# A change to a kernel

A Trainium2 kernel in Tile. Each change is traced through the code before it is run; then its result is given, and at the end why.

## The inputs

From the reference program:

~~~python
D_MODEL = 1024
BATCH = 1
SEQ = 1024
DEPTH = 1
PLE_DIM = 256
LN_EPS = 1e-5
DEEPNORM_ALPHA = (2 * DEPTH) ** 0.25
DEEPNORM_BETA = (8 * DEPTH) ** -0.25
GM_CHUNK = 128
GM_GROUPS = 8
GM_WIDTH = D_MODEL
GM_GROUP_DIM = GM_WIDTH // GM_GROUPS
SSD_INNER = 2 * D_MODEL
SSD_HEAD_DIM = 64
SSD_HEADS = SSD_INNER // SSD_HEAD_DIM
SSD_GROUPS = 8
SSD_HEADS_PER_GROUP = SSD_HEADS // SSD_GROUPS
SSD_STATE = 128
SSD_CONV = 4
SSD_CHUNK = 128
SSD_CONV_DIM = SSD_INNER + 2 * SSD_GROUPS * SSD_STATE
PEER_HEADS = 8
PEER_NKEYS = 128
PEER_EXPERTS = PEER_NKEYS * PEER_NKEYS
PEER_DKEY = 256
PEER_HALF = PEER_DKEY // 2
PEER_TOPK = 16
PEER_TOKEN_BLOCK = 128
N_BRANCHES = 2
IN_COLS = 2 * GM_WIDTH + SSD_INNER + SSD_CONV_DIM + SSD_HEADS + N_BRANCHES * D_MODEL
kernel_name = 'hybrid_gmlp_ssd_peer_block'
_first_inputs = setup_inputs
_narrow_inputs = setup_inputs
~~~

The reference program's inputs, by name, type and shape:

~~~text
x: float32 [1, 1024, 1024]
p: float32 [1, 1, 1024, 256]
w_in: float32 [1, 1024, 10272]
b_gate: float32 [1, 2048]
gm_ln_g: float32 [1, 1024]
gm_ln_b: float32 [1, 1024]
gm_w_s: float32 [1, 8, 128, 128]
gm_b_s: float32 [1, 8, 128]
gm_w_out: float32 [1, 1024, 1024]
ssd_conv_w: float32 [1, 4, 4096]
ssd_conv_b: float32 [1, 4096]
ssd_dt_bias: float32 [1, 32]
ssd_a_log: float32 [1, 32]
ssd_d: float32 [1, 32]
ssd_norm_w: float32 [1, 2048]
ssd_w_out: float32 [1, 2048, 1024]
w_o: float32 [1, 1024, 1024]
ln1_g: float32 [1, 1024]
ln1_b: float32 [1, 1024]
peer_w_q: float32 [1, 1024, 2048]
peer_k1: float32 [1, 8, 128, 128]
peer_k2: float32 [1, 8, 128, 128]
peer_u: float32 [1, 16384, 1024]
peer_v: float32 [1, 16384, 1024]
ple_w_proj: float32 [1, 256, 1024]
ple_w_gate: float32 [1, 1024, 1024]
ple_b_gate: float32 [1, 1024]
ln2_g: float32 [1, 1024]
ln2_b: float32 [1, 1024]
~~~

## The kernel

This version passes the check below. Parts that the changes do not touch are left out, as marked.

~~~python
import math
from contextlib import ExitStack
import concourse.bass as bass
import concourse.tile as tile
from concourse import mybir
from concourse._compat import with_exitstack
F32 = mybir.dt.float32
F32R = mybir.dt.float32r
I32 = mybir.dt.int32
U32 = mybir.dt.uint32
BF16 = mybir.dt.bfloat16
AF = mybir.ActivationFunctionType
OP = mybir.AluOpType
PSUM = bass.MemoryType.PSUM
DRAM = bass.MemoryType.DRAM
D = 1024
S = 1024
KD = D // 128
# ... lines 19 to 25 stand in the diff
TOPK = 16
OFF = [sum(TOPK // (a + 1) for a in range(n)) for n in range(TOPK + 1)]
PAIRS = HEADS * TOPK
O1_ACT = 1
LAG = 6
QLAG = 4
TOGETHER = 2000
NOSYNC = mybir.DependencyInfo(mybir.DependencyClass.NoSync, mybir.DependencyReason.DATA)
RING = 12
PARTS = 2
# ... lines 36 to 42 stand in the diff
SIDE = (0.82, 0.78, 0.80, 0.66, 0.78)
ALPHA = 2 ** 0.25
EPS = 1e-5
def chain(gens):
    for g in gens:
        yield from g
def take(g, n):
    for _ in range(n):
# ... lines 51 to 61 left out
def rows(ap, off, n, parts=128, stride=0):
    return bass.AP(tensor=ap.tensor, offset=ap.offset + off, ap=[[stride, parts], [1, n]])
@with_exitstack
def block_kernel(ctx, tc, a, out):
    nc = tc.nc
    V, A, PE, DMA, POOL = nc.vector, nc.scalar, nc.tensor, nc.sync, nc.gpsimd
    cst = ctx.enter_context(tc.tile_pool(name="cst", bufs=1))
    dram = ctx.enter_context(tc.tile_pool(name="dram", bufs=1, space=DRAM))
    ring = ctx.enter_context(tc.tile_pool(name="ring", bufs=RING))
    peer = ctx.enter_context(tc.tile_pool(name="peer", bufs=1))
    wp = ctx.enter_context(tc.tile_pool(name="wp", bufs=2))
    psv = ctx.enter_context(tc.tile_pool(name="psv", bufs=1, space=PSUM))
    ident = cst.tile([128, 128], F32, name="ident")
    tri = cst.tile([128, 128], F32, name="tri")
    ones = cst.tile([128, 128], F32, name="ones")
# ... lines 77 to 83 left out
    V.memset(ones, 1.0)
    V.memset(eps, EPS)
    POOL.affine_select(out=tri, in_=ones, pattern=[[1, 128]], compare_op=OP.is_ge, fill=0.0,
                       base=0, channel_multiplier=-1)
    POOL.affine_select(out=ident, in_=tri, pattern=[[-1, 128]], compare_op=OP.is_ge, fill=0.0,
# ... lines 89 to 91 left out
    def load(name, shape, src=None):
        t = cst.tile(shape, F32, name="c_" + name)
        DMA.dma_start(t, a[name] if src is None else src)
        return t
    hist = cst.tile([128, 32, 3], F32, name="hist")
    with tc.high_priority(offset=-CST):
# ... lines 98 to 101 left out
        gmb = load("gmb", [128, 8])
        dcol = load("dcol", [128, 16])
        normw = load("normw", [128, 16])
        dtb = load("dt_bias", [128, NCOL], rows(a["dt_bias"], 0, NCOL))
        alog = load("a_log", [128, NCOL], rows(a["a_log"], 0, NCOL))
        nega = cst.tile([128, NCOL], F32, name="nega")
        A.activation(nega, alog, AF.Exp)
        V.tensor_scalar_mul(nega, nega, -1.0)
    users = []
    def split(hi, lo, src):
# ... lines 112 to 120 stand in the diff
            A.copy(hi, raw)
            V.tensor_sub(lo, raw, hi.bitcast(F32))
        return hi, lo
    def mm3(p, lhs, rhs, start, stop, skip=False):
        (lh, ll), (rh, rl) = lhs, rhs
        PE.matmul(p, lhsT=lh, rhs=rh, start=start, stop=False, skip_group_check=skip)
        PE.matmul(p, lhsT=lh, rhs=rl, start=False, stop=False, skip_group_check=skip)
        PE.matmul(p, lhsT=ll, rhs=rh, start=False, stop=stop, skip_group_check=skip)
    def channel_major(src, xh, xl):
        hi, lo = weights(src, KD, 128)
        p = ps["mm"].tile([128, xh.shape[2]], F32, name="mm")
        for k in range(KD):
            mm3(p, (hi[:, k], lo[:, k]), (xh[:, k], xl[:, k]), k == 0, k == KD - 1)
        return p
    def token_major(src, xh, xl, nk=KD):
        nb = xh.shape[2] // 128
        pp = [ps["mm"].tile([128, min(2, nb - c), 256], F32, name="mm") for c in range(0, nb, 2)]
        for kk in range(0, nk, 4):
            n = min(4, nk)
            hi, lo = weights(src[kk // 4], n, 256)
            for c in range(nb):
                for k in range(n):
                    t = slice(c * 128, c * 128 + 128)
                    mm3(pp[c // 2][:, c % 2, :], (xh[:, kk + k, t], xl[:, kk + k, t]),
                        (hi[:, k], lo[:, k]), kk + k == 0 and c % 2 == 0, kk + k == nk - 1, True)
        return [(slice(2 * i, 2 * i + p.shape[1]), p) for i, p in enumerate(pp)]
    def rstd_of(var, n, pool):
        sd = pool.tile([128, n], F32, name="sd", tag="sd", bufs=2)
        A.activation(sd, var, AF.Sqrt, bias=eps)
        V.reciprocal(sd, sd)
        return sd
    def normalize(x, st, pool):
# ... lines 153 to 156 left out
        V.scalar_tensor_tensor(nm, mv[:, 0:1], -1.0, rs, op0=OP.mult, op1=OP.mult)
        A.activation(x, x, AF.Identity, scale=rs, bias=nm)
    ps, ps_es, phase, tk_, selects = {}, [None], [0], [None], []
    x1_d, base_d, vi_d, idx_t, idxT_t, gate_t, sel_t, s_d, g_d, state_d = [{} for _ in range(10)]
    tokens = {}
    def prepare(gi):
        T = GROUPS[gi][0] * 128
        t0 = 128 * sum(g[0] for g in GROUPS[:gi])
        where = ("left", "right")[gi % 2]
        es = ExitStack()
# ... lines 167 to 177 stand in the diff
        T = NB * 128
        unit = UNIT * NB / 4
        t0 = 128 * sum(g[0] for g in GROUPS[:gi])
        side_, other = ("left", "right")[::1 if gi % 2 == 0 else -1]
        if gi == 0:
            prepare(0)
        es, xp, xh, xl = tokens.pop(gi)
        ps_es[0] = ExitStack()
        psm = ps["mm"] = ps_es[0].enter_context(tc.tile_pool(name="psm", bufs=4, space=PSUM))
        pst = ps["mt"] = ps_es[0].enter_context(tc.tile_pool(name="pst", bufs=2, space=PSUM))
        phase[0] = 0
        tk_es = ExitStack()
        if selects:
            tk_[0] = tk_es.enter_context(tc.tile_pool(name="tk", bufs=1, side=other))
        previous = chain(list(selects))
        selects.clear()
        def beside(n=BESIDE):
            for _ in range(n):
# ... lines 196 to 206 stand in the diff
                for cc, p in token_major(a["w_v"][u], xh, xl):
                    A.activation(v[:, cc, u * 256:u * 256 + 256], p, AF.Gelu_apprx_tanh)
                for c in range(NB):
# ... lines 210 to 290 stand in the diff
                split(gh[:, g], gl[:, g], mixf)
                beside()
                yield 1.2 * unit
            m0 = []
            for j in range(8):
                pg = channel_major(a["w_g"][j], xh, xl)
                sg = gb.tile([128, T], F32, name="sg", tag="t1", bufs=3)
                A.activation(sg, pg, AF.Sigmoid, bias=bgate[:, j:j + 1])
                py = channel_major(a["gm_w_out"][j], gh, gl)
                V.tensor_mul(sg, sg, py)
                m0.append(dram.tile([128, T], F32, name=f"m0_{gi}_{j}"))
                DMA.dma_start(m0[j], sg)
# ... lines 303 to 310 left out
        yp = sc.enter_context(tc.tile_pool(name="yp", bufs=1, side=side_))
        yfh = yp.tile([128, 8, T], F32R, name="yfh")
        yfl = yp.tile([128, 8, T], F32R, name="yfl")
        rrow = yp.tile([128, T], F32, name="rrow")
        with tc.tile_pool(name="sa", bufs=1, side=side_) as sa, tc.tile_pool(name="sb", bufs=2, side=side_) as sb:
            def conv(p, u, name):
                xin = sb.tile([128, T + 3], F32, name="xin")
                if gi > 0:
                    V.tensor_copy(xin[:, :3], hist[:, u, :])
                else:
                    V.memset(xin[:, :3], 0.0)
# ... lines 322 to 328 stand in the diff
                                           op0=OP.mult, op1=OP.add)
                A.activation(xc, xc, AF.Silu)
                return xc
            bT, cT, xs, zs, arows, btok, cbm = [{} for _ in range(7)]
            def make_bc(g):
                bT[g] = conv(channel_major(a["w_xbc"][16 + g], xh, xl), 16 + g, "bT")
                yield unit
                cT[g] = conv(channel_major(a["w_xbc"][24 + g], xh, xl), 24 + g, "cT")
                yield unit
            def make_x(j):
                arows[j] = sb.tile([128, 2, T], F32, name="arow_t")
                DMA.dma_start(arows[j], bass.AP(tensor=arow.tensor, offset=arow.offset + 2 * j * T,
                                                ap=[[0, 128], [T, 2], [1, T]]))
                xs[j] = conv(channel_major(a["w_xbc"][j], xh, xl), j, "xs")
                yield unit
                zp = channel_major(a["w_z"][j], xh, xl)
                zs[j] = sb.tile([128, T], F32, name="zs")
                A.activation(zs[j], zp, AF.Silu)
                yield unit
            def core_g(g):
                pb = pst.tile([128, NB, 128], F32, name="mt", tag="mt")
                for c in range(NB):
                    PE.transpose(pb[:, c, :], bT[g][:, c * 128:c * 128 + 128], ident)
                btok[g] = sa.tile([128, NB, 128], F32, name="btok")
                A.copy(btok[g], pb)
                pcb = pst.tile([128, NB, 128], F32, name="mt", tag="mt")
                for c in range(NB):
                    t = slice(c * 128, c * 128 + 128)
                    PE.matmul(pcb[:, c, :], lhsT=bT[g][:, t], rhs=cT[g][:, t], start=True, stop=True)
                cbm[g] = sa.tile([128, NB, 128], F32, name="cbm")
                V.tensor_mul(cbm[g], pcb, tri[:, None, :].to_broadcast([128, NB, 128]))
            def core(j):
                g = j // 2
                arow_t = arows.pop(j)
                hs = slice(2 * j, 2 * j + 2)
                dec = sa.tile([128, 2, NB, 128], F32, name="dec")
                for h in range(2):
                    for c in range(NB):
# ... lines 367 to 373 stand in the diff
                    PE.transpose(px[:, c].rearrange("p h d -> p (h d)"), xs[j][:, c * 128:c * 128 + 128], ident)
                xdt = sa.tile([128, NB, 2, 64], F32, name="xdt")
                xdd = sa.tile([128, NB, 2, 64], F32, name="xdd")
                for o, sc_ in ((xdd, dtd), (xdt, dt)):
                    V.tensor_mul(o, px, sc_[:, :, hs].unsqueeze(3).to_broadcast([128, NB, 2, 64]))
                pst_ = pst.tile([128, NB, 2, 64], F32, name="mt", tag="mt")
                for c in range(NB):
                    PE.matmul(pst_[:, c].rearrange("p h d -> p (h d)"), lhsT=btok[g][:, c, :],
                              rhs=xdd[:, c].rearrange("p h d -> p (h d)"), start=True, stop=True)
                pv = sa.tile([128, NB, 2, 64], F32, name="pv")
                if gi > 0:
                    DMA.dma_start(pv[:, 0], state_d[gi - 1, j])
                for c in range(NB if gi < NG - 1 else NB - 1):
                    if c + gi == 0:
                        A.copy(pv[:, 1], pst_[:, 0])
                        continue
                    for h in range(2):
                        V.scalar_tensor_tensor(pv[:, (c + 1) % NB, h], pv[:, c, h],
                                               cdec[:, c, 2 * j + h:2 * j + h + 1], pst_[:, c, h],
                                               op0=OP.mult, op1=OP.add)
                if gi < NG - 1:
                    state_d[gi, j] = dram.tile([128, 2, 64], F32, name=f"state_{gi}_{j}")
                    DMA.dma_start(state_d[gi, j], pv[:, 0])
                V.tensor_mul(dec, dec, cbm[g].unsqueeze(1).to_broadcast([128, 2, NB, 128]))
                V.tensor_mul(ce, ce, cT[g].unsqueeze(1).to_broadcast([128, 2, T]))
                yield 0.2 * unit
                py = pst.tile([128, NB, 128], F32, name="mt", tag="mt")
                for c in range(NB):
                    for h in range(2):
                        o = py[h * 64:h * 64 + 64, c, :]
                        PE.matmul(o, lhsT=xdt[:, c, h, :], rhs=dec[:, h, c, :], start=True, stop=(c + gi == 0),
                                  tile_position=(0, h * 64))
                        if c + gi > 0:
                            PE.matmul(o, lhsT=pv[:, c, h, :], rhs=ce[:, h, c * 128:c * 128 + 128],
                                      start=False, stop=True, tile_position=(0, h * 64))
                y = sa.tile([128, T], F32, name="y")
# ... lines 410 to 428 stand in the diff
                    yield unit
# ... lines 430 to 442 stand in the diff
            PE.matmul(ss, lhsT=ones, rhs=rrow, start=True, stop=True)
            A.activation(rrow, ss, AF.Sqrt, bias=eps, scale=1.0 / 2048)
            V.reciprocal(rrow, rrow)
        mp_es = ExitStack()
        mp = mp_es.enter_context(tc.tile_pool(name="mp", bufs=1, side=other))
        mh = mp.tile([128, 8, T], F32R, name="mh")
        ml = mp.tile([128, 8, T], F32R, name="ml")
        with tc.tile_pool(name="mb", bufs=2, side=side_) as mb:
            for j in range(8):
                ya = mb.tile([128, T], F32, name="ya")
                m0t = mb.tile([128, T], F32, name="m0t")
# ... lines 454 to 460 stand in the diff
                V.tensor_add(ya, ya, py)
                V.tensor_mul(ya, ya, sg)
                V.tensor_add(ya, ya, m0t)
                split(mh[:, j], ml[:, j], ya)
                yield 2 * unit
        sc.close()
        phase[0] = 2
        q0_es = ExitStack()
        q0 = q0_es.enter_context(tc.tile_pool(name="q0", bufs=1, side=side_))
        x1 = q0.tile([128, NB, 1024], F32, name="x1")
# ... lines 471 to 498 stand in the diff
                mv = qb.tile([128, 2], F32, name="mv")
                V.bn_aggr(mv, st[:, c])
                rs = rstd_of(mv[:, 1:2], 1, qb)
                V.scalar_tensor_tensor(x1[:, c], x1[:, c], mv[:, 0:1], lg, op0=OP.subtract, op1=OP.mult)
                V.scalar_tensor_tensor(x1[:, c], x1[:, c], rs, lb, op0=OP.mult, op1=OP.add)
                if mode == "gather":
                    x1_d[gi, c] = dram.tile([128, 1024], F32, name=f"x1_{gi}_{c}")
                    DMA.dma_start(x1_d[gi, c], x1[:, c])
            for u in range(4):
                for cc, p in token_major([a["ple_w_proj"][u]], ph, pl, 2):
                    A.copy(proj[:, cc, u * 256:u * 256 + 256], p)
                yield 0.5 * unit
            for c in range(NB):
                for k4 in range(2):
                    pt = pst.tile([128, 4, 128], F32, name="mt", tag="mt")
                    for k in range(4):
                        kk = 4 * k4 + k
                        PE.transpose(pt[:, k, :], x1[:, c, kk * 128:kk * 128 + 128], ident)
                    sl = (slice(None), slice(4 * k4, 4 * k4 + 4), slice(c * 128, c * 128 + 128))
# ... lines 518 to 523 stand in the diff
                qT = qb.tile([128, T], F32, name="qT")
                A.copy(qT, p)
                pk = pst.tile([128, NB, 128], F32, name="mt", tag="mt")
                for c in range(NB):
                    PE.matmul(pk[:, c, :], lhsT=qT[:, c * 128:c * 128 + 128], rhs=kT,
                              start=True, stop=True)
                sk = qb.tile([128, NB, 128], F32, name="sk")
                A.copy(sk, pk)
                for c in range(NB):
                    top16(sk[:, c, :], vi[:, c, 0, u, :], vi[:, c, 1, u, :].bitcast(U32), qb, 128)
                yield 1.16 * unit
            for c in range(NB):
                vi_d[gi, c] = dram.tile([128, 2, 16, TOPK], F32, name=f"vi_{gi}_{c}")
                DMA.dma_start(vi_d[gi, c], vi[:, c])
        qa_es.close()
        if mode == "gather":
            with tc.tile_pool(name="pb", bufs=2, side=side_) as qb:
                prepare(gi + 1)
                yield from ple(gi, NB, x1, proj, xh, xl, plb, qb)
# ... lines 543 to 547 left out
        ahp = ah_es.enter_context(tc.tile_pool(name="ahp", bufs=2, side="right"))
        tk_[0] = tk_es.enter_context(tc.tile_pool(name="tk", bufs=1, side="right"))
        ahead = dense_scores(gi, xh, xl, ahp)
        with tc.tile_pool(name="pb", bufs=2) as qb:
            yield from merge((ple(gi, NB, x1, proj, xh, xl, plb, qb), 8 * unit),
# ... lines 553 to 557 left out
        yield from merge((take(ahead, AHEAD[1]), AHEAD[1] * unit), (dense_gates(gi, NB, pst), 38 * NB))
        yield from ahead
        phase[0] = 4
        ah_es.close()
        ps_es[0].close()
        yield from dense(gi, t0, NB, xh, xl)
        es.close()
    def ple(gi, NB, x1, proj, xh, xl, plb, qb):
# ... lines 566 to 578 stand in the diff
        V.max(val[:, 0:8], src)
        V.max_index(ind[:, 0:8], val[:, 0:8], src)
        V.match_replace(rest, val[:, 0:8], src, -3.0e38)
        V.max(val[:, 8:16], rest)
        V.max_index(ind[:, 8:16], val[:, 8:16], rest)
    def select(gi, c):
        mode, tk = GROUPS[gi][1], tk_[0]
        vi = tk.tile([128, 2, 16, TOPK], F32, name="vit")
        DMA.dma_start(vi, vi_d[gi, c])
# ... lines 588 to 592 left out
        while a0 < TOPK:
            n = OFF[a0 + 1] - OFF[a0]
            a1 = max(x for x in range(TOPK) if OFF[x + 1] - OFF[x] == n) + 1
            sh = [128, HEADS, a1 - a0, n]
            V.tensor_tensor(cand[:, :, OFF[a0]:OFF[a1]].rearrange("p h (a b) -> p h a b", b=n),
                            vv[:, :, 0, a0:a1].unsqueeze(3).to_broadcast(sh),
                            vv[:, :, 1, 0:n].unsqueeze(2).to_broadcast(sh), op=OP.add)
# ... lines 600 to 613 left out
        sh = [128, H2, TOPK, TOPK]
        cmp = tk.tile(sh, BF16, name="cmp")
        tmp = tk.tile(sh, BF16, name="tmp")
# ... lines 617 to 624 left out
        for h2 in range(0, HEADS, H2):
            hs = slice(h2, h2 + H2)
            V.tensor_tensor(cmp, pf[:, hs].unsqueeze(3).to_broadcast(sh),
                            off16[:, None, None, :].to_broadcast(sh), op=OP.is_ge)
            V.tensor_mul(tmp, cmp, d1[:, hs].unsqueeze(2).to_broadcast(sh))
            total(sel[0][:, hs])
            yield 2.2
            V.tensor_mul(tmp, cmp, doff16[:, None, None, :].to_broadcast(sh))
# ... lines 633 to 635 left out
            V.tensor_tensor(cmp, ob.unsqueeze(3).to_broadcast(sh),
                            iota16[:, None, None, :].to_broadcast(sh), op=OP.is_equal)
            V.tensor_mul(tmp, cmp, ii[:, hs, 1, :].unsqueeze(2).to_broadcast(sh))
# ... lines 639 to 642 left out
        pr = tk.tile([128, HEADS, TOPK], F32, name="pr")
        V.tensor_sub(pr, best, best[:, :, 0:1].to_broadcast(sh3))
        A.activation(pr, pr, AF.Exp)
        sm = tk.tile([128, HEADS, 1], F32, name="sm")
        V.tensor_reduce(sm, pr, axis=mybir.AxisListType.X, op=OP.add)
        V.reciprocal(sm, sm)
        V.tensor_mul(pr, pr, sm.to_broadcast(sh3))
        prf = pr.rearrange("p h k -> p (h k)")
        pt = ps["mt"].tile([128, 512], F32, name="mt", tag="mt")
        if mode == "gather":
# ... lines 653 to 655 left out
            for p in range(PARTS):
                part = slice(p * PP, p * PP + PP)
                ixf = tk.tile([128, PARTS, PP], F32, name="ixf")
                V.scalar_tensor_tensor(ixf, twice(sel[0][:, part]), 128.0, twice(sel[1][:, part]),
                                       op0=OP.mult, op1=OP.add)
                V.tensor_copy(idx_t[gi, c][:, part], ixf[:, 0])
                transposed(ixT[:, p], pt[:, p * 128:p * 128 + 128], ixf)
            gate_t[gi, c] = peer.tile([128, PAIRS], F32, name=f"gate{gi}_{c}")
            A.copy(gate_t[gi, c], prf)
# ... lines 665 to 677 left out
        ts = [ring.tile([128, 1024], F32, name="row", tag="row") for _ in range(2)]
# ... lines 679 to 708 left out
        t = ring.tile([128, 1024], F32, name="row", tag="row")
# ... lines 710 to 718 left out
    def experts_u(gi, c):
        x1 = peer.tile([128, 1024], F32, name="x1b", tag="x1b", bufs=2)
# ... lines 721 to 733 left out
    def experts_v(gi, c, r0, part):
# ... lines 735 to 740 left out
        with tc.high_priority(offset=LEAD):
            transposed(wT, ps["mm"].tile([128, 128], F32, name="mm"), act_t[gi, c, part])
        for r in range(QR):
# ... lines 744 to 766 left out
            with tc.high_priority(offset=TOGETHER):
                for h, q in ((0, 2), (0, 1), (0, 0), (1, 3), (1, 2), (1, 1), (1, 0)):
                    tc.add_manual_dep(product(h, q), first.name, NOSYNC, reason="side by side")
        if last:
            finish(acc, pacc, g, b, r0, peer)
    def experts_v_dve(gi, c, r0, part):
        if part == PARTS - VDVE[c]:
            vacc_[0] = finish_base(base_d[gi][c])
        acc, w = vacc_[0], act_t[gi, c, part]
        for k in range(PP):
# ... lines 777 to 780 left out
            u = V.scalar_tensor_tensor(acc, t, w[:, 0, k:k + 1], acc, op0=OP.mult, op1=OP.add)
# ... lines 782 to 786 left out
    def experts(blocks):
# ... lines 788 to 790 left out
        yield from take(first, PP)
        for n, g in enumerate(second):
            if n == len(second) - 1:
                yield from g
            else:
                yield from merge((g, 1.0), (take(first, PP), 1.0))
    def dense_scores(gi, xh, xl, pool):
        for i2 in range(sum(AHEAD)):
            p = channel_major(a["peer_uT"][i2], xh, xl)
            w = pool.tile([128, xh.shape[2]], F32, name="sah")
            A.activation(w, p, AF.Gelu_apprx_tanh)
            s_d[gi, i2] = dram.tile([128, xh.shape[2]], F32, name=f"s_{gi}_{i2}")
            DMA.dma_start(s_d[gi, i2], w)
            yield UNIT * xh.shape[2] / 512
    def dense_gates(gi, NB, pst):
        with tc.tile_pool(name="da", bufs=1) as da, tc.tile_pool(name="db", bufs=3) as db:
# ... lines 807 to 809 left out
            T = NB * 128
            sT = da.tile([128, 3, T], F32, name="sT")
            for c in range(NB):
                DMA.dma_start(sT[:, :, c * 128:c * 128 + 128], sel_t[gi, c])
            g_d[gi] = dram.tile([T // TC, 128, 128 * TC], F32, name=f"g_{gi}")
            for c in range(T // TC):
                gt = db.tile([128, 128, TC], F32, name="gt", bufs=2)
                for n4 in range(0, TC, 4):
                    p = pst.tile([128, 4, 128], F32, name="mt", tag="mt")
                    for i in range(4):
                        n = c * TC + n4 + i
                        o1 = db.tile([128, 128], F32, name="o1")
                        if i < O1_ACT:
                            A.activation(o1, iota, AF.Abs, scale=-1.0, bias=sT[:, 0, n:n + 1])
                            A.activation(o1, o1, AF.Relu, scale=-1.0, bias=1.0)
                        else:
                            V.tensor_scalar(o1, iota, sT[:, 0, n:n + 1], None, op0=OP.is_equal)
                        o2 = db.tile([128, 128], F32, name="o2")
                        V.tensor_scalar(o2, iota, sT[:, 1, n:n + 1], sT[:, 2, n:n + 1],
                                        op0=OP.is_equal, op1=OP.mult)
                        PE.matmul(p[:, i, :], lhsT=o1, rhs=o2, start=True, stop=True)
                    A.copy(gt[:, :, n4:n4 + 4].rearrange("p i t -> p t i"), p)
                    yield 1.2
                gf = gt.rearrange("p i t -> p (i t)")
                for b in range(0, 128 * TC, 2048):
                    DMA.dma_start(g_d[gi][c, :, b:b + 2048], gf[:, b:b + 2048])
    def dense(gi, t0, NB, xh, xl):
        T = NB * 128
        with tc.tile_pool(name="ea", bufs=1) as ea, tc.tile_pool(name="eb", bufs=2) as eb, \
                tc.tile_pool(name="pse", bufs=2, space=PSUM) as pse, \
                tc.tile_pool(name="pso", bufs=4, space=PSUM) as pso:
            ps["mm"] = pse
            acc = ea.tile([128, NB, 1024], F32, name="eacc")
            for c in range(NB):
                DMA.dma_start(acc[:, c], base_d[gi][c])
            st = ea.tile([128, NB, 2, 6], F32, name="bnst")
            n_st, n_b = sum(AHEAD) // I2B, 128 // I2B
            key = {b: (b + 0.5) / n_st if b < n_st else (b - n_st + 0.5) / (n_b - n_st) for b in range(n_b)}
            order = sorted(range(n_b), key=lambda b: -key[b])
            gte, ready = [None], {}
            def piece(i2):
                if i2 % GI == 0:
                    gte[0] = eb.tile([128, T // TC, GI, TC], F32, name="gte")
                    with tc.high_priority(offset=AHEAD_G):
                        DMA.dma_start(gte[0].rearrange("p c i t -> p c (i t)"),
                                      g_d[gi][:, :, i2 * TC:(i2 + GI) * TC].rearrange("c p n -> p c n"))
                w = eb.tile([128, T], F32, name="ew", bufs=4)
                if i2 < sum(AHEAD):
                    with tc.high_priority(offset=AHEAD_G):
                        DMA.dma_start(w, s_d[gi, i2])
                else:
                    p = channel_major(a["peer_uT"][i2], xh, xl)
# ... lines 862 to 868 stand in the diff
                yield UNIT * NB / 4
            for step, b in enumerate(order):
                last = step == n_b - 1
                if last:
                    lg, lb = finish_loads()
                for h in range(2):
                    po = [pso.tile([128, 512], F32, name="po") for c in range(NB)]
                    for i in range(0, I2B, 2):
                        vh, vl = weights(a["peer_vd"][(b * I2B + i) // 2, h], 2, 512)
                        for c in range(NB):
                            t = slice(c * 128, c * 128 + 128)
                            for k in range(2):
                                wh, wl = ready[b * I2B + i + k]
                                mm3(po[c], (wh[:, t], wl[:, t]), (vh[:, k], vl[:, k]),
                                    i + k == 0, i + k == I2B - 1)
                        yield UNIT * NB / 4
                        if not last:
                            piece(order[step + 1] * I2B + h * I2B // 2 + i // 2)
# ... lines 887 to 893 stand in the diff
                normalize(acc[:, c], st[:, c], ea)
                V.tensor_mul(acc[:, c], acc[:, c], lg)
                V.tensor_add(acc[:, c], acc[:, c], lb)
                DMA.dma_start(out[t0 + c * 128:t0 + c * 128 + 128, :], acc[:, c])
    side = []
    r0 = 0
    for gi in range(NG):
        owed = 0.0
        for cost in front(gi):
# ... lines 903 to 905 left out
            while side and owed > 0:
                step = next(side[0], None)
                if step is None:
                    side.pop(0)
                else:
                    owed -= step
        if GROUPS[gi][1] == "gather":
            selects += [select(gi, c) for c in range(GROUPS[gi][0])]
            side += [experts([(gi, c, r0 + c * 128) for c in range(GROUPS[gi][0])])]
        r0 += GROUPS[gi][0] * 128
    if side:
        ps["mm"] = ctx.enter_context(tc.tile_pool(name="psl", bufs=1, space=PSUM))
    for g in side:
        for _ in g:
            pass
def _layout(i):
# ... lines 922 to 937 left out
    r["xT"] = x.T.reshape(8, 128, 1024).transpose(1, 0, 2)
    r["pT"] = f["p"][0, 0].T.reshape(2, 128, 1024).transpose(1, 0, 2)
# ... lines 940 to 943 left out
    r["w_dt"] = w[:, o3:o4].reshape(8, 128, 32).transpose(1, 0, 2)
# ... lines 945 to 956 left out
    r["wst"] = f["gm_w_s"][0].transpose(2, 0, 1)
    r["gmbs"] = f["gm_b_s"][0]
    r["gmg"] = col(f["gm_ln_g"][0])
    r["gmb"] = col(f["gm_ln_b"][0])
# ... lines 961 to 967 left out
    for n in ("ln1_g", "ln1_b", "ln2_g", "ln2_b", "ple_b_gate", "peer_u", "peer_v"):
        r[n] = f[n][0]
    return {k: np.ascontiguousarray(v) for k, v in r.items()}
def kernel(**inputs):
    import concourse.bacc as _bacc
    from concourse.bass_utils import run_bass_kernel_spmd as _run
# ... lines 974 to 984 left out
~~~

## The check

Each version is built for the chip and then run in the instruction-level simulator with its race detector on. The run must end, and the outputs must be finite and agree with the reference within bounds. A version can fail by a data race, a semaphore race, a deadlock, NaN or inf, wrong values, a read of memory that it has not written, or a refusal by the build. The simulator fills memory that was never written with NaN and refuses most reads of bytes that still belong to an earlier tile. Tile gives a tile its slot at its first write; tiles of one tag take their slots in the order in which the code first writes them, while other ready work may be reordered; a deadlock over slots is found when the kernel is built. The race detector takes semaphore waits and drains, with what follows from them, as order. Queue order serves between TensorE's matmuls and transposes, except in the row-tile case below; on another engine it does not order a compute instruction's write after an earlier compute instruction's read, whatever the distance. It also counts as data races, when nothing orders them, two engines on one PSUM bank and 32-partition quadrant, reads included; two matmuls from different row tiles of one tiling mode into one bank and quadrant; and two Pool instructions in which different Q7 cores both read or both write the same 16 partitions, the cores being counted from each operand's start partition. A wait on an engine's compute instruction covers its earlier compute instructions. Most reads of SBUF or PSUM bytes last written under another tensor's name are refused, padding included.

## Change 1, to the kernel above

~~~diff
--- before.py
+++ after.py
@@ -19,7 +19,7 @@
 GROUPS = [(2, "gather"), (3, "gather"), (3, "dense")]
 NG = len(GROUPS)
 I2B = 8
-TC, GI = 32, 4
+TC, GI = 32, 2
 AHEAD = (22, 20, 6)
 NCOL = 32
 HEADS = 8
@@ -36,7 +36,8 @@
 VDVE = (0, 0, 0, 0)
 BESIDE = 3
 CST = 300
-AHEAD_W = (20, 20)
+AHEAD_W = (150, 100)
+NRAW, NHI = 3, 5
 AHEAD_G = 40
 LEAD = 50
 UNIT = 5.35
@@ -112,9 +113,9 @@
         A.copy(hi, src)
         V.tensor_sub(lo, src, hi.bitcast(F32))
     def weights(src, k, n):
-        raw = wp.tile([128, k, n], F32, name="raw", tag="raw", bufs=4)
-        hi = wp.tile([128, k, n], F32R, name="whi", tag="whi", bufs=3)
-        lo = wp.tile([128, k, n], F32R, name="wlo", tag="wlo", bufs=3)
+        raw = wp.tile([128, k, n], F32, name="raw", tag="raw", bufs=NRAW)
+        hi = wp.tile([128, k, n], F32R, name="whi", tag="whi", bufs=NHI)
+        lo = wp.tile([128, k, n], F32R, name="wlo", tag="wlo", bufs=NHI)
         with tc.high_priority(offset=AHEAD_W[0]):
             DMA.dma_start(raw, src)
         with tc.high_priority(offset=AHEAD_W[1]):
@@ -167,11 +168,10 @@
         xp = es.enter_context(tc.tile_pool(name="xp", bufs=1, side=where))
         xh = xp.tile([128, KD, T], F32R, name="xh")
         xl = xp.tile([128, KD, T], F32R, name="xl")
-        with tc.tile_pool(name="xr", bufs=4, side=where) as xr:
-            for k in range(KD):
-                raw = xr.tile([128, T], F32, name="xraw")
-                DMA.dma_start(raw, a["xT"][:, k, t0:t0 + T])
-                split(xh[:, k], xl[:, k], raw)
+        for k in range(0, KD, 2):
+            raw = wp.tile([128, 2, T], F32, name="raw", tag="raw", bufs=NRAW)
+            DMA.dma_start(raw, a["xT"][:, k:k + 2, t0:t0 + T])
+            split(xh[:, k:k + 2], xl[:, k:k + 2], raw)
         tokens[gi] = es, xp, xh, xl
     def front(gi):
         NB, mode = GROUPS[gi]
@@ -196,11 +196,6 @@
                 next(previous, None)
         with tc.tile_pool(name="ga", bufs=1, side=side_) as ga, \
                 tc.tile_pool(name="gb", bufs=2, side=side_) as gb:
-            wst = ga.tile([128, 8, 128], F32, name="wst")
-            DMA.dma_start(wst, a["wst"])
-            add = ga.tile([128, 8, 128], F32, name="add")
-            DMA.dma_start(add, rows(a["gmbs"], 0, 1024))
-            V.tensor_mul(wst, wst, tri[:, None, :].to_broadcast([128, 8, 128]))
             v = ga.tile([128, NB, 1024], F32, name="v")
             st = ga.tile([128, NB, 4, 6], F32, name="st")
             for u in range(4):
@@ -210,81 +205,86 @@
                     V.bn_stats(st[:, c, u, :], v[:, c, u * 256:u * 256 + 256])
                 beside()
                 yield 2 * unit
-            with tc.tile_pool(name="sd", bufs=1, side=side_) as sd:
-                raw = wp.tile([128, KD, NCOL], F32, name="raw", tag="raw", bufs=4)
-                DMA.dma_start(raw, a["w_dt"])
-                dh = wp.tile([128, KD, NCOL], F32R, name="whi", tag="whi", bufs=3)
-                dl = wp.tile([128, KD, NCOL], F32R, name="wlo", tag="wlo", bufs=3)
-                split(dh, dl, raw)
-                pw = psm.tile([NCOL, T], F32, name="mm")
-                for k in range(KD):
-                    mm3(pw, (dh[:, k], dl[:, k]), (xh[:, k], xl[:, k]), k == 0, k == KD - 1)
-                dtw = gb.tile([NCOL, T], F32, name="dtw", tag="t1", bufs=3)
-                A.copy(dtw, pw)
-                pd = pst.tile([128, NB, NCOL], F32, name="mt", tag="mt")
-                for c in range(NB):
-                    PE.transpose(pd[:, c, :], dtw[:, c * 128:c * 128 + 128], ident[:NCOL, :NCOL])
-                sh = [128, NB, NCOL]
-                dt = xp.tile(sh, F32, name="dt")
-                V.tensor_add(dt, pd, dtb[:, None, :].to_broadcast(sh))
-                e = sd.tile(sh, F32, name="e")
-                A.activation(e, dt, AF.Abs)
-                A.activation(e, e, AF.Exp, scale=-1.0)
-                r = sd.tile(sh, F32, name="r")
-                V.tensor_scalar_add(r, e, 2.0)
-                V.reciprocal(r, r)
-                V.tensor_mul(e, e, r)
-                V.tensor_mul(r, e, e)
-                q = sd.tile(sh, F32, name="q")
-                V.tensor_scalar_mul(q, r, 2.0 / 17)
-                for n in (15, 13, 11, 9, 7, 5, 3):
-                    V.scalar_tensor_tensor(q, q, 2.0 / n, r, op0=OP.add, op1=OP.mult)
-                V.scalar_tensor_tensor(q, q, 2.0, e, op0=OP.add, op1=OP.mult)
-                V.scalar_tensor_tensor(dt, dt, 0.0, q, op0=OP.max, op1=OP.add)
-                V.tensor_mul(e, dt, nega[:, None, :].to_broadcast(sh))
-                pc = pst.tile([128, 2, NB * NCOL], F32, name="mt", tag="mt")
-                dtaf = e.rearrange("p c h -> p (c h)")
-                PE.matmul(pc[:, 0, :], lhsT=tri, rhs=dtaf, start=True, stop=True)
-                PE.matmul(pc[:, 1, :], lhsT=ones, rhs=dtaf, start=True, stop=True)
-                acs = xp.tile(sh, F32, name="acs")
-                acsf = acs.rearrange("p c h -> p (c h)")
-                A.copy(acsf, pc[:, 0, :])
-                cdec = xp.tile(sh, F32, name="cdec")
-                A.activation(cdec.rearrange("p c h -> p (c h)"), pc[:, 1, :], AF.Exp)
-                dtd = xp.tile(sh, F32, name="dtd")
-                dtdf = dtd.rearrange("p c h -> p (c h)")
-                V.tensor_sub(dtdf, pc[:, 1, :], acsf)
-                A.activation(dtdf, dtdf, AF.Exp)
-                V.tensor_mul(dtd, dtd, dt)
-                pt = pst.tile([NB * NCOL, 128], F32, name="mt", tag="mt")
-                PE.transpose(pt, acsf, ident)
-                act = sd.tile([NB * NCOL, 128], F32, name="q")
-                A.copy(act, pt)
-                arow = dram.tile([NCOL, NB, 128], F32, name=f"arow{gi}")
-                for c in range(NB):
-                    DMA.dma_start(arow[:, c, :], act[c * NCOL:(c + 1) * NCOL, :])
+            raw = wp.tile([128, KD, NCOL], F32, name="raw", tag="raw", bufs=NRAW)
+            DMA.dma_start(raw, a["w_dt"])
+            dh = wp.tile([128, KD, NCOL], F32R, name="whi", tag="whi", bufs=NHI)
+            dl = wp.tile([128, KD, NCOL], F32R, name="wlo", tag="wlo", bufs=NHI)
+            split(dh, dl, raw)
+            pw = psm.tile([NCOL, T], F32, name="mm")
+            for k in range(KD):
+                mm3(pw, (dh[:, k], dl[:, k]), (xh[:, k], xl[:, k]), k == 0, k == KD - 1)
+            dtw = gb.tile([NCOL, T], F32, name="dtw", tag="t1", bufs=3)
+            A.copy(dtw, pw)
+            pd = pst.tile([128, NB, NCOL], F32, name="mt", tag="mt")
+            for c in range(NB):
+                PE.transpose(pd[:, c, :], dtw[:, c * 128:c * 128 + 128], ident[:NCOL, :NCOL])
+            sh = [128, NB, NCOL]
+            dt = xp.tile(sh, F32, name="dt")
+            V.tensor_add(dt, pd, dtb[:, None, :].to_broadcast(sh))
+            erq = gb.tile([128, T], F32, name="erq", tag="t1", bufs=3)
+            e, r, q = [erq[:, n * NB * NCOL:(n + 1) * NB * NCOL].rearrange("p (c h) -> p c h", c=NB) for n in range(3)]
+            A.activation(e, dt, AF.Abs)
+            A.activation(e, e, AF.Exp, scale=-1.0)
+            V.tensor_scalar_add(r, e, 2.0)
+            V.reciprocal(r, r)
+            V.tensor_mul(e, e, r)
+            V.tensor_mul(r, e, e)
+            V.tensor_scalar_mul(q, r, 2.0 / 17)
+            for n in (15, 13, 11, 9, 7, 5, 3):
+                V.scalar_tensor_tensor(q, q, 2.0 / n, r, op0=OP.add, op1=OP.mult)
+            V.scalar_tensor_tensor(q, q, 2.0, e, op0=OP.add, op1=OP.mult)
+            V.scalar_tensor_tensor(dt, dt, 0.0, q, op0=OP.max, op1=OP.add)
+            V.tensor_mul(e, dt, nega[:, None, :].to_broadcast(sh))
+            pc = pst.tile([128, 2, NB * NCOL], F32, name="mt", tag="mt")
+            dtaf = e.rearrange("p c h -> p (c h)")
+            PE.matmul(pc[:, 0, :], lhsT=tri, rhs=dtaf, start=True, stop=True)
+            PE.matmul(pc[:, 1, :], lhsT=ones, rhs=dtaf, start=True, stop=True)
+            acs = xp.tile(sh, F32, name="acs")
+            acsf = acs.rearrange("p c h -> p (c h)")
+            A.copy(acsf, pc[:, 0, :])
+            cdec = xp.tile(sh, F32, name="cdec")
+            A.activation(cdec.rearrange("p c h -> p (c h)"), pc[:, 1, :], AF.Exp)
+            dtd = xp.tile(sh, F32, name="dtd")
+            dtdf = dtd.rearrange("p c h -> p (c h)")
+            V.tensor_sub(dtdf, pc[:, 1, :], acsf)
+            A.activation(dtdf, dtdf, AF.Exp)
+            V.tensor_mul(dtd, dtd, dt)
+            pt = pst.tile([NB * NCOL, 128], F32, name="mt", tag="mt")
+            PE.transpose(pt, acsf, ident)
+            act = gb.tile([NB * NCOL, 128], F32, name="act", tag="t1", bufs=3)
+            A.copy(act, pt)
+            arow = dram.tile([NCOL, NB, 128], F32, name=f"arow{gi}")
+            for c in range(NB):
+                DMA.dma_start(arow[:, c, :], act[c * NCOL:(c + 1) * NCOL, :])
             for c in range(NB):
                 normalize(v[:, c], st[:, c], gb)
-            for g4 in range(0, 8, 4):
-                pr = pst.tile([128, 4, 128], F32, name="mt", tag="mt")
-                PE.matmul(pr.rearrange("p g t -> p (g t)"), lhsT=ones,
-                          rhs=wst[:, g4:g4 + 4].rearrange("p g t -> p (g t)"), start=True, stop=True)
-                for g in range(g4, g4 + 4):
-                    V.scalar_tensor_tensor(add[:, g], pr[:, g - g4], gmb[:, g:g + 1], add[:, g],
-                                           op0=OP.mult, op1=OP.add)
+            ws, adds = {}, {}
+            def spatial(g):
+                w = ws[g] = gb.tile([128, 128], F32, name="wst", bufs=3)
+                add = adds[g] = gb.tile([128, 1, 128], F32, name="add", bufs=3)
+                with tc.high_priority(offset=AHEAD_W[0]):
+                    DMA.dma_start(w, a["wst"][:, g, :])
+                    DMA.dma_start(add[:, 0], rows(a["gmbs"], g * 128, 128))
+                V.tensor_mul(w, w, tri)
+                pr = pst.tile([128, 128], F32, name="mt", tag="mt")
+                PE.matmul(pr, lhsT=ones, rhs=w, start=True, stop=True)
+                V.scalar_tensor_tensor(add[:, 0], pr, gmb[:, g:g + 1], add[:, 0], op0=OP.mult, op1=OP.add)
+            spatial(0)
             gh = ga.tile([128, 8, T], F32R, name="gh")
             gl = ga.tile([128, 8, T], F32R, name="gl")
             for g in range(8):
+                if g < 7:
+                    spatial(g + 1)
                 p = channel_major(a["w_u"][g], xh, xl)
                 ug = gb.tile([128, T], F32, name="ug", tag="t1", bufs=3)
                 A.activation(ug, p, AF.Gelu_apprx_tanh)
                 pm = pst.tile([128, NB, 128], F32, name="mt", tag="mt")
                 for c in range(NB):
-                    PE.matmul(pm[:, c, :], lhsT=v[:, c, g * 128:g * 128 + 128], rhs=wst[:, g, :],
+                    PE.matmul(pm[:, c, :], lhsT=v[:, c, g * 128:g * 128 + 128], rhs=ws[g],
                               start=True, stop=True)
-                mix = gb.tile([128, NB, 128], F32, name="mix")
+                mix = gb.tile([128, T], F32, name="mix", tag="t1", bufs=3).rearrange("p (c t) -> p c t", c=NB)
                 V.scalar_tensor_tensor(mix, pm, gmg[:, g:g + 1],
-                                       add[:, g:g + 1, :].to_broadcast([128, NB, 128]),
+                                       adds[g].to_broadcast([128, NB, 128]),
                                        op0=OP.mult, op1=OP.add)
                 mixf = mix.rearrange("p c t -> p (c t)")
                 V.tensor_mul(mixf, mixf, ug)
@@ -322,7 +322,7 @@
                 A.copy(xin[:, 3:], p)
                 if gi < NG - 1:
                     V.tensor_copy(hist[:, u, :], xin[:, T:])
-                xc = sb.tile([128, T], F32, name=name, bufs=1 if name == "bT" else 2)
+                xc = sb.tile([128, T], F32, name=name, bufs=2 if name == "xs" else 1)
                 A.activation(xc, xin[:, 3:], AF.Identity, bias=convb[:, u:u + 1], scale=convw[:, u, 3:4])
                 for s in (1, 2, 3):
                     V.scalar_tensor_tensor(xc, xin[:, 3 - s:T + 3 - s], convw[:, u, 3 - s:4 - s], xc,
@@ -367,7 +367,7 @@
                         A.activation(dec[:, h, c, :], arow_t[:, h, c * 128:c * 128 + 128], AF.Relu,
                                      scale=-1.0, bias=acs[:, c, 2 * j + h:2 * j + h + 1])
                 A.activation(dec, dec, AF.Exp, scale=-1.0)
-                ce = sa.tile([128, 2, T], F32, name="ce")
+                ce = arow_t
                 A.activation(ce, arow_t, AF.Exp)
                 px = pst.tile([128, NB, 2, 64], F32, name="mt", tag="mt")
                 for c in range(NB):
@@ -410,19 +410,19 @@
                 V.scalar_tensor_tensor(y, xs.pop(j), dcol[:, j:j + 1], py.rearrange("p c t -> p (c t)"),
                                        op0=OP.mult, op1=OP.add)
                 V.tensor_mul(y, y, zs.pop(j))
-                sq = rrow if j == 0 else sa.tile([128, T], F32, name="sq")
-                A.activation(sq, y, AF.Square)
-                if j > 0:
-                    V.tensor_add(rrow, rrow, sq)
                 hi, lo = yfh[:, j % 8], yfl[:, j % 8]
                 A.activation(hi, y, AF.Copy, scale=normw[:, j:j + 1])
                 V.scalar_tensor_tensor(lo, y, normw[:, j:j + 1], hi.bitcast(F32),
                                        op0=OP.mult, op1=OP.subtract)
+                sq = rrow if j == 0 else y
+                A.activation(sq, y, AF.Square)
+                if j > 0:
+                    V.tensor_add(rrow, rrow, sq)
                 yield 0.25 * unit
             def first_half():
                 for j in range(8):
                     p = channel_major(a["ssd_w_out"][j, 0], yfh, yfl)
-                    o = sb.tile([128, T], F32, name="yo")
+                    o = sb.tile([128, T + 3], F32, name="xin")[:, :T]
                     A.copy(o, p)
                     yacc.append(dram.tile([128, T], F32, name=f"yacc_{gi}_{j}"))
                     DMA.dma_start(yacc[j], o)
@@ -430,13 +430,13 @@
             yield from make_bc(0)
             yield from make_x(0)
             for j in range(16):
-                if j % 2 == 1 and j < 15:
-                    yield from make_bc(j // 2 + 1)
                 if j < 15:
                     yield from make_x(j + 1)
                 if j % 2 == 0:
                     core_g(j // 2)
                 yield from core(j)
+                if j % 2 == 1 and j < 15:
+                    yield from make_bc(j // 2 + 1)
                 if j == 7:
                     yield from first_half()
             ss = psm.tile([128, T], F32, name="mm")
@@ -454,7 +454,7 @@
                 DMA.dma_start(ya, yacc[j])
                 DMA.dma_start(m0t, m0[j])
                 pg = channel_major(a["w_g"][8 + j], xh, xl)
-                sg = mb.tile([128, T], F32, name="sg")
+                sg = mb.tile([128, T], F32, name="sg", bufs=1)
                 A.activation(sg, pg, AF.Sigmoid, bias=bgate[:, 8 + j:9 + j])
                 V.tensor_mul(sg, sg, rrow)
                 py = channel_major(a["ssd_w_out"][j, 1], yfh, yfl)
@@ -471,28 +471,28 @@
         st = q0.tile([128, NB, 4, 6], F32, name="st")
         for c in range(NB):
             DMA.dma_start(x1[:, c], a["x"][t0 + c * 128:t0 + c * 128 + 128, :])
-        plb = q0.tile([128, 1024], F32, name="plb")
+        lg = q0.tile([128, 1024], F32, name="lg")
         qa_es = ExitStack()
         lq = qa_es.enter_context(tc.tile_pool(name="lq", bufs=1, side=side_))
-        lg = lq.tile([128, 1024], F32, name="lg")
         lb = lq.tile([128, 1024], F32, name="lb")
-        pT = lq.tile([128, 2, T], F32, name="pT")
-        DMA.dma_start(pT, a["pT"][:, :, t0:t0 + T])
         DMA.dma_start(lg, rows(a["ln1_g"], 0, 1024))
         DMA.dma_start(lb, rows(a["ln1_b"], 0, 1024))
-        DMA.dma_start(plb, rows(a["ple_b_gate"], 0, 1024))
-        ph = lq.tile([128, 2, T], F32R, name="ph")
-        pl = lq.tile([128, 2, T], F32R, name="pl")
         for u in range(4):
+            if u == 2:
+                pT = ring.tile([128, 1024], F32, name="row", tag="row")[:, :2 * T].rearrange(
+                    "p (k t) -> p k t", k=2)
+                DMA.dma_start(pT, a["pT"][:, :, t0:t0 + T])
             for cc, p in token_major(a["w_o"][u], mh, ml):
                 s = x1[:, cc, u * 256:u * 256 + 256]
                 V.scalar_tensor_tensor(s, s, ALPHA, p, op0=OP.mult, op1=OP.add)
             for c in range(NB):
                 V.bn_stats(st[:, c, u, :], x1[:, c, u * 256:u * 256 + 256])
-            if u == 1:
-                split(ph, pl, pT)
             yield 2 * unit
         mp_es.close()
+        lp = qa_es.enter_context(tc.tile_pool(name="lp", bufs=1, side=side_))
+        ph = lp.tile([128, 2, T], F32R, name="ph")
+        pl = lp.tile([128, 2, T], F32R, name="pl")
+        split(ph, pl, pT)
         proj = q0.tile([128, NB, 1024], F32, name="proj")
         with tc.tile_pool(name="qa", bufs=1, side=side_) as qa, tc.tile_pool(name="qb", bufs=2, side=side_) as qb:
             for c in range(NB):
@@ -518,6 +518,9 @@
                     split(xh[sl], xl[sl], pt)
             vi = qa.tile([128, NB, 2, 16, TOPK], F32, name="vi")
             for u in range(16):
+                if u == 4:
+                    plb = lg
+                    DMA.dma_start(plb, rows(a["ple_b_gate"], 0, 1024))
                 p = channel_major(a["w_q"][u], xh, xl)
                 kT = qb.tile([128, 128], F32, name="kT", bufs=3)
                 DMA.dma_start(kT, a["kT"][:, u, :])
@@ -566,13 +569,14 @@
         base_d[gi] = dram.tile([NB, 128, 1024], F32, name=f"base_{gi}")
         for u in range(4):
             cs = slice(u * 256, u * 256 + 256)
-            sg = qb.tile([128, NB, 256], F32, name="psg")
+            sg = qb.tile([128, NB, 256], F32, name="psg", bufs=1)
             for cc, p in token_major(a["ple_w_gate"][u], xh, xl):
                 V.tensor_add(sg[:, cc], p, plb[:, None, cs].to_broadcast([128, p.shape[1], 256]))
             A.activation(sg, sg, AF.Sigmoid)
-            V.tensor_mul(sg, sg, proj[:, :, cs])
-            V.scalar_tensor_tensor(sg, x1[:, :, cs], ALPHA, sg, op0=OP.mult, op1=OP.add)
-            DMA.dma_start(base_d[gi][:, :, cs].rearrange("c p n -> p c n"), sg)
+            b = proj[:, :, cs]
+            V.tensor_mul(b, sg, b)
+            V.scalar_tensor_tensor(b, x1[:, :, cs], ALPHA, b, op0=OP.mult, op1=OP.add)
+            DMA.dma_start(base_d[gi][:, :, cs].rearrange("c p n -> p c n"), b)
             yield 2 * UNIT * NB / 4
     def top16(src, val, ind, pool, n):
         rest = pool.tile([128, n], F32, name="rest", tag="rest")
@@ -862,7 +866,7 @@
                     A.activation(w, p, AF.Gelu_apprx_tanh)
                 w3 = w.rearrange("p (c t) -> p c t", t=TC)
                 V.tensor_mul(w3, w3, gte[0][:, :, i2 % GI, :])
-                ready[i2] = [eb.tile([128, T], F32R, name=n, bufs=I2B + 5) for n in ("ewh", "ewl")]
+                ready[i2] = [eb.tile([128, T], F32R, name=n, bufs=I2B + 3) for n in ("ewh", "ewl")]
                 split(*ready[i2], w)
             for i in range(I2B):
                 piece(order[0] * I2B + i)
@@ -887,7 +891,8 @@
                             yield UNIT * NB / 4
                     for c in range(NB):
                         o = acc[:, c, h * 512:h * 512 + 512]
-                        V.tensor_add(o, o, po[c])
+                        with tc.high_priority(offset=AHEAD_G):
+                            V.tensor_add(o, o, po[c])
                         if last:
                             V.bn_stats(st[:, c, h, :], o)
             for c in range(NB):
~~~

### Trace

1. Hunks in order.
- `GI` 4→2: `gte` tile and its `g_d` slice.
- `AHEAD_W`, `NRAW, NHI = 3, 5`: priorities; tag `raw` 4→3, `whi`/`wlo` 3→5.
- `prepare`: `xr` pool gone, token pairs go through tag `raw`.
- gMLP front: whole `wst`/`add` gone; `sd` pool gone, `e`, `r`, `q` become slices of `erq` on tag `t1`; `act` and `mix` also on `t1`; `spatial(g)` makes per-group `wst`/`add`, 3 bufs, with one `mt` PSUM tile.
- SSD: `cT` 2→1 buf, `ce = arow_t`, `sq = y`, `yo` uses tag `xin`, `make_bc` moves after `core(j)`.
- `mb`: `sg` 1 buf.
- `q0`: `plb` shares `lg`; `pT` comes from `ring`; `ph`/`pl` go to a late pool `lp`.
- `ple`: `psg` 1 buf, result built in `proj`.
- `dense`: `ewh`/`ewl` 13→11 bufs; the `po` add gets high priority.

2. `GI = 2`. `gte` is `[128, T // TC, GI, TC]` = [128,12,2,32] and the slice is `i2 * TC:(i2 + GI) * TC`, 64 columns viewed as (i t). Pieces come as `order[step + 1] * I2B + h * I2B // 2 + i // 2`: for block b, 8b+0..3 in h=0 and 8b+4..7 in h=1. They are consecutive from an even start, so each even piece loads and the odd one reads `i2 % GI` = 1. Indices agree.

3. `weights` and `prepare`. The largest `raw` is 1024 floats (8×128, 4×256, 2×512); `[128, 2, T]` is at most 768. Raw is consumed by the split at once. `hi`/`lo` are used before any yield in `channel_major`, `token_major` and `dense`, so a tile's old slot-mate is always finished in code order. k = 0,2,4,6 fills all eight planes of `xh`, `xl`.

4. `erq`. Three slices of 32·NB floats need 96·NB, the tile has T = 128·NB; first trip NB=2: 192 of 256. `e` is written by Abs, `r` by the add, `q` by the multiply, each before its first read. `t1` with 3 bufs: `dtw`, `erq`, `act` are three live at most, then `ug`, `mix` per group. Tile `ug(1)` takes an older slot: those users precede it. `act` has NB·32 ≤ 96 partitions, and only those are stored.

5. `spatial`. `spatial(0)`, then at g=0 `spatial(1)`, ..., at g=6 `spatial(7)`; g=7 none. Two groups are live with 3 bufs. `rows(a["gmbs"], g * 128, 128)` matches the earlier 1024-long row cut in eight. The masked `w` feeds `PE.matmul(pr, lhsT=ones, rhs=w...)`, giving column sums, times `gmb`, plus the bias: the same formula as before. `adds[g]` [128,1,128] broadcasts to NB. `pr` and `pm` alternate on `mt`; `pr` is read by the add in the same call, so no slot is held over.

6. SSD with single `bT`/`cT`. Is group 0's `cT` still needed when group 1's is written? Trips: j=0: `make_x(1)`, `core_g(0)`, `core(0)`; j=1: `make_x(2)`, `core(1)`, then `make_bc(1)`; j=2: `make_x(3)`, `core_g(1)`. The last reader of `cT[0]` is `core(1)`, before `make_bc(1)`. At j=15 the guard `j < 15` stops it; groups 1..7 come after j=1,...,13. `xs`, `zs`, `arow_t` have two live at most (j and j+1), with 2 bufs, since `make_x(j+2)` follows `core(j)`.

7. `ce = arow_t`: the Relu activations read it, then Exp writes it in place. Both are on ScalarE, where queue order alone does not order a write after a read. Between them `A.activation(dec, dec, AF.Exp, scale=-1.0)` reads what the Relus wrote, so its wait covers the earlier Relus. The read is over by then. The `ce` values are the same exp of the same row. `make_x` gives each j a fresh load.

8. `sq = y`. `hi` (ScalarE) and `lo` (VectorE) read `y` before Square overwrites it; Tile orders the cross-engine write after `lo`, and `lo` itself reads `hi`. For j=0 the square goes to `rrow`, then is accumulated. `first_half` uses `[:, :T]` of an `xin` tile, written whole by the copy before its DMA; later conv tiles write `[:3]` and `[3:]` themselves.

9. `lg`/`plb`. `lg` is read in the layer-norm loop, before the u loop; at u=4 the bias row overwrites it. Tile tracks that the DMA follows the reads. `ple` runs after the loop, in both modes, and sees the bias. `lg` lives in `q0`, which outlives `qa_es`.

10. `pT` in `ring`: a slot held over two yields while the experts also take rows. Could a cycle close? A 12th later row would wait on `split(ph, pl, pT)` only if the other eleven slots were all still held; that split waits on `lp` and possibly on `mh`/`ml` going away, hence on the u=3 products. Those share `mm` order with an expert's `transposed(wT, ps["mm"]...)`. For a cycle, a row that finds the other eleven slots held, by rows taken before `pT` too, and such a transpose must fall in the single yield before u=3: 2·unit = 8.0 for NB=3, about 6 owed. Row step costs are on left-out lines; the printed ones do not establish that all eleven are held.

11. `ple`: `V.tensor_mul(b, sg, b)` works in place at identical addresses, then adds ALPHA·x1 and is stored from `proj`. Column slices are disjoint across u, and a later u does not reread an earlier slice. `psg` with one buffer only serialises.

12. `ewh` with 11 bufs. Current block: 8 tiles, live until h=1. New pieces in h=0: after i=0,2,4,6, four more, 12 live against 11. So the fourth new piece must wait for tile 0 of the current block, last read at h=1, i=0, later in the code. Is it a cycle?

13. Followed: the h=1, i=0 products need `po`, and `vh`/`vl`. `pso` has 4 slots and NB=3, so the second and third h=1 tiles need h=0 adds, which depend on h=0 products and on earlier work on `acc`. `vh`/`vl` follow the fourth piece's own weights in tag order; those weights and its PSUM `p` are consumed before or outside the `ewh` slot. Nothing on the path needs the waiting split. As other ready work may be reordered, the adds and products proceed (the added `tc.high_priority(offset=AHEAD_G)` favours the adds), tile 0 is released, and the split goes on. The fifth new piece (after h=1, i=0) needs tile 1, already read there; the sixth needs tile 2, read at i=2. At the last step no pieces are made. No cycle.

14. Space. `wp` grows 4·4·4 KiB (hi and lo, two more each: 16 KiB) less 4 KiB, net 12 KiB. `dense` saves 2·2·1.5 = 6 KiB in `ew*` and 2·3 = 6 KiB in `gte`: level. Front saves about 9 KiB, and SSD about 9 KiB (`ce` 3, `sq` 1.5, `yo` 3, `cT` 1.5), so these grow near 3 KiB. Totals cannot be formed from the printed pools, so no refusal is shown.

15. Weighing. The riskiest new access is the fourth next-block piece taking the twelfth of eleven `ewh` slots; it is closed by the independence of `mm3(po[c], ...)` at h=1, i=0 from that piece. Residual risks are a slot deadlock there or in `ring`, then space in the SSD phase. Values are unchanged by every other hunk. The forecast is a pass.

Verdict before the run: it passes the check (chance of passing: 73 in 100).

### Result

The version passed the check. It also gave the right result on a Trainium2 chip.

## Why change 1 passed

A near version was refused by the build:

~~~text
ValueError: Not enough space for pool "xp" with 25.5 kb per partition, max_allocated=0 in MemoryType.SB. There was 23.0625 kb per partition left
  Pool allocated at kernel.py:168
  line 987, in kernel: block_kernel(tc, args, out)
~~~

From that version to this one:

~~~diff
--- before.py
+++ after.py
@@ -169,9 +169,8 @@
         xh = xp.tile([128, KD, T], F32R, name="xh")
         xl = xp.tile([128, KD, T], F32R, name="xl")
-        with tc.tile_pool(name="xr", bufs=2, side=where) as xr:
-            for k in range(KD):
-                raw = xr.tile([128, T], F32, name="xraw")
-                DMA.dma_start(raw, a["xT"][:, k, t0:t0 + T])
-                split(xh[:, k], xl[:, k], raw)
+        for k in range(0, KD, 2):
+            raw = wp.tile([128, 2, T], F32, name="raw", tag="raw", bufs=NRAW)
+            DMA.dma_start(raw, a["xT"][:, k:k + 2, t0:t0 + T])
+            split(xh[:, k:k + 2], xl[:, k:k + 2], raw)
         tokens[gi] = es, xp, xh, xl
     def front(gi):
@@ -571,11 +570,12 @@
         for u in range(4):
             cs = slice(u * 256, u * 256 + 256)
-            sg = qb.tile([128, NB, 256], F32, name="psg")
+            sg = qb.tile([128, NB, 256], F32, name="psg", bufs=1)
             for cc, p in token_major(a["ple_w_gate"][u], xh, xl):
                 V.tensor_add(sg[:, cc], p, plb[:, None, cs].to_broadcast([128, p.shape[1], 256]))
             A.activation(sg, sg, AF.Sigmoid)
-            V.tensor_mul(sg, sg, proj[:, :, cs])
-            V.scalar_tensor_tensor(sg, x1[:, :, cs], ALPHA, sg, op0=OP.mult, op1=OP.add)
-            DMA.dma_start(base_d[gi][:, :, cs].rearrange("c p n -> p c n"), sg)
+            b = proj[:, :, cs]
+            V.tensor_mul(b, sg, b)
+            V.scalar_tensor_tensor(b, x1[:, :, cs], ALPHA, b, op0=OP.mult, op1=OP.add)
+            DMA.dma_start(base_d[gi][:, :, cs].rearrange("c p n -> p c n"), b)
             yield 2 * UNIT * NB / 4
     def top16(src, val, ind, pool, n):
~~~

The tightest place the runs show is `prepare(gi + 1)`, called inside pool `pb` with `x1`, `proj` and the old tokens still held. The rule, from the message, is that a pool must fit in the space left.

For NB=3, `xh` and `xl` take 12 KiB each; `dt`, `acs`, `cdec` and `dtd` add 0.375 KiB each: 25.5 KiB, the size in the message, against 23.0625 left. With `bufs=1`, `psg` ([128, NB, 256]) gives back 3 KiB if the current group has NB=3: 26.0625, a margin of 0.5625. With NB=2 it would give 25.0625, still short, so the refused call is likely the one from group 1, preparing group 2.

That margin would not hold the near version's `xr`, 2 × 1.5 KiB, opened after `xp`. The tokens now go through `wp`'s `raw` slot: `[128, 2, T]` is 3 KiB inside an existing 4 KiB slot. So both hunks are likely needed; either alone was not run.

Values survive: `V.tensor_mul(b, sg, b)` rewrites only its own columns of `proj`, not read by a later `u`, and the store reads `proj` itself.

The trace in hindsight. The forecast was right. Steps 12 and 13 decided it, and the pass settles the `ewh` slots and the `ring` doubt of step 10 for the build. Step 14 is false in its product: "grows 4·4·4 KiB" is 64 KiB, while two more slots of `whi` and of `wlo` are 2·2·4 = 16 KiB. It also never summed the phase where `prepare` runs beside `pb`, which the near version shows to be the tight one; step 15 put the space risk in the SSD phase. Step 3 sized the token pair against the `raw` slot, and step 11 checked values and reuse; neither counted the room left beside `pb`. Step 10's row costs rested on left-out lines.

To carry over. When a change enlarges a shared pool, add up the space at the point where the next group's pool opens beside the current group's live ones, including buffer counts and any pool nested after it.
